# A change to a kernel

A Trainium2 kernel in Tile. Each change is traced through the code before it is run; then its result is given, and at the end why.

## The inputs

From the reference program:

~~~python
D_MODEL = 1024
BATCH = 1
SEQ = 1024
DEPTH = 2
GRID_W = 64
CTX_LEN = 256
HEAD_DIM = 64
ATTN_HEADS = 8
ATTN_KV_HEADS = 2
ATTN_GROUP = ATTN_HEADS // ATTN_KV_HEADS
ATTN_WIDTH = ATTN_HEADS * HEAD_DIM
KV_WIDTH = ATTN_KV_HEADS * HEAD_DIM
ATTN_SCALE = HEAD_DIM ** -0.5
Q_BLOCK = 128
ROPE_THETA = 10000.0
HYENA_WIDTH = 256
HYENA_ORDER = 2
SHORT_CONV = 3
FILTER_BANDS = 16
FILTER_EMB = 1 + 2 * FILTER_BANDS
FILTER_HIDDEN = 64
HYENA_TARGET = 1e-2
HYENA_FAST_DECAY_PCT = 0.3
HYENA_SLOW_DECAY_PCT = 1.5
HYENA_MIN_DECAY = math.log(HYENA_TARGET) / HYENA_SLOW_DECAY_PCT
HYENA_MAX_DECAY = math.log(HYENA_TARGET) / HYENA_FAST_DECAY_PCT
GLA_HEADS = 4
GLA_DK = 32
GLA_DV = 64
GLA_K_WIDTH = GLA_HEADS * GLA_DK
GLA_V_WIDTH = GLA_HEADS * GLA_DV
GLA_GATE_RANK = 16
GLA_GATE_TAU = 16.0
GLA_CHUNK = 64
MIX_WIDTH = ATTN_WIDTH + HYENA_WIDTH + GLA_V_WIDTH
FFN_HIDDEN = -(-8 * D_MODEL // (3 * 256)) * 256
N_MOD = 6
NORM_EPS = 1e-6
IN_WIDTH = sum(IN_SPLITS)
~~~

The reference program's inputs, by name, type and shape:

~~~text
x: float32 [1, 1024, 1024]
c: float32 [1, 1024]
ctx: float32 [1, 256, 1024]
c_ctx: float32 [1024]
ada_w: float32 [2, 1024, 6144]
ada_b: float32 [2, 6144]
norm1_g: float32 [2, 1024]
w_in: float32 [2, 1024, 2336]
q_norm_g: float32 [2, 64]
k_norm_g: float32 [2, 64]
hy_conv_w: float32 [2, 3, 768]
hy_conv_b: float32 [2, 768]
filt_w1: float32 [2, 33, 64]
filt_b1: float32 [2, 64]
filt_w2: float32 [2, 64, 64]
filt_b2: float32 [2, 64]
filt_w3: float32 [2, 64, 1024]
filt_freq: float32 [2, 64]
hy_bias: float32 [2, 2, 256]
gla_gate_w: float32 [2, 2, 16, 128]
gla_gate_b: float32 [2, 2, 128]
out_norm_g: float32 [2, 1024]
w_out: float32 [2, 1024, 1024]
norm2_g: float32 [2, 1024]
ffn_w1: float32 [2, 1024, 2816]
ffn_w3: float32 [2, 1024, 2816]
ffn_w2: float32 [2, 2816, 1024]
final_norm_g: float32 [1024]
~~~

## The kernel

This version passes the check below. Parts that the changes do not touch are left out, as marked.

~~~python
import math
from contextlib import ExitStack
import numpy as np
import concourse.bass as bass
import concourse.tile as tile
from concourse import mybir
F32 = mybir.dt.float32
F32R = mybir.dt.float32r
BF16 = mybir.dt.bfloat16
U32 = mybir.dt.uint32
AF = mybir.ActivationFunctionType
ALU = mybir.AluOpType
AX = mybir.AxisListType
P = 128
D = 1024
KC = D // P
NLAT, NCTX = 1024, 256
NTOK = NLAT + NCTX
BLK = [(0, 512), (512, 512), (1024, 256)]
DEPTH = 2
HID = 2816
NHC = HID // P
EPS = 1e-6
TWO_PI = 2.0 * math.pi
MAGIC = 1.5 * 2.0 ** 23
C_Q, C_K, C_V, C_HY, C_GQ, C_GK, C_GV, C_GR, C_GF = 0, 512, 640, 768, 1536, 1664, 1792, 2048, 2304
R_ADAB, R_N1, R_N2, R_CW, R_CB, R_HB, R_GB, R_ON, R_END = 0, 48, 56, 64, 82, 88, 92, 94, 102
def _round12(a):
    b = np.asarray(a, np.float32).view(np.uint32).astype(np.uint64)
    b = (b + 0x7FF + ((b >> 12) & 1)) & ~np.uint64(0xFFF)
    return b.astype(np.uint32).view(np.float32)
def _hilo(m):
    m = np.asarray(m, np.float64)
    hi = _round12(m.astype(np.float32))
    lo = _round12((m - hi).astype(np.float32))
    return hi, lo
def _pk(m):
    t, k = m.shape
    return np.stack([x.reshape(t // P, P, k).transpose(1, 0, 2).reshape(P, -1) for x in _hilo(m)])
# ... lines 40 to 55 left out
    def half(L):
        k, s = np.arange(L // 2), np.arange(L // 2)
        return np.cos(np.pi * (2 * k[None] + 1) * (2 * s[:, None] + 1) / (2 * L))
# ... lines 59 to 88 left out
OFF = {}
# ... lines 90 to 93 left out
DFT_W = _o
HYB = {1024: 6, 512: 4, 256: 8, "my": 6, "spec": 3, "t": 2}
class Builder:
    def __init__(self, tc, A, out, dbg=None):
        self.tc, self.nc, self.A, self.out = tc, tc.nc, A, out
        self.dbg = dbg or {}
        self.uid = 0
        self.epoch, self.sines = None, []
    def nm(self, s):
        self.uid += 1
        return f"{s}_{self.uid}"
    def dump(self, name, ap):
        if name in self.dbg:
            self.nc.sync.dma_start(out=self.dbg[name], in_=ap)
    def pool(self, name, bufs=1, **kw):
        return self.tc.tile_pool(name=self.nm(name), bufs=bufs, **kw)
    def t(self, pool, shape, dt, tag, bufs=None):
        kw = {} if bufs is None else {"bufs": bufs}
        return pool.tile(shape, dt, name=self.nm(tag), tag=tag, **kw)
    def ps(self, role=None):
        role = self.role if role is None else role
        if role is None:
            role = self.cyc[self.nps % len(self.cyc)]
            self.nps += 1
        banks = self.banks[role]
        self.turn[role] = (self.turn[role] + 1) % len(banks)
        return self.psum.tile([P, 512], F32, name=self.nm("ps"), tag=f"ps{banks[self.turn[role]]}", bufs=1)
    def roles(self, *banks):
        self.banks, self.turn = banks, [-1] * len(banks)
    def act_table(self, name):
        if self.epoch is not None:
            self.epoch.__exit__(None, None, None)
        ins = self.nc.scalar.preload_act_table_set(name)
        self.tc.keep_in_program_order(ins)
        for i in self.sines:
            self.tc.add_manual_dep(ins.ins, i.ins.name,
                                   mybir.DependencyInfo(mybir.DependencyClass.NoSync, mybir.DependencyReason.DATA), reason="sine")
        self.sines = []
        self.epoch = self.tc.issue_after(getattr(ins, "ins", ins))
        self.epoch.__enter__()
    def mm(self, out, w, x, start, stop, **kw):
        self.nc.tensor.matmul(out, w, x, start=start, stop=stop, **kw)
    def mm3(self, out, w, x, start, stop, **kw):
        self.mm(out, w[0], x[0], start, False, **kw)
        self.mm(out, w[0], x[1], False, False, **kw)
        self.mm(out, w[1], x[0], False, stop, **kw)
    def tr(self, out, in_, n=P):
        self.nc.tensor.transpose(out, in_, self.ident[:n, :n])
    def lo(self, eng, out, x, hi):
        eng.tensor_tensor(out=out, in0=x, in1=hi.bitcast(F32), op=ALU.subtract)
# ... lines 144 to 156 left out
    def setup(self, es):
# ... lines 158 to 160 left out
        self.psum = es.enter_context(tc.tile_pool(name="psum", bufs=8, space=bass.MemoryType.PSUM))
        self.const = es.enter_context(tc.tile_pool(name="const", bufs=1, side="right"))
        self.dram = es.enter_context(tc.tile_pool(name="dram", bufs=1, space=bass.MemoryType.DRAM))
# ... lines 164 to 199 left out
    def vectors(self, vp, silb, ahead):
        nc, A = self.nc, self.A
        for srcs in ((("c", None, 8), ("c_ctx", None, 8)),
# ... lines 203 to 227 left out
            for n, dst, cnt in srcs:
                if dst is not None:
                    o = ps[:, at[n]:at[n] + 2 * cnt].rearrange("p (l c) -> p l c", l=2)
                    nc.vector.tensor_scalar_mul(self.vecs[:, :, dst:dst + cnt], o, -0.5 if n == "out_norm_g" else 1.0)
    def ada_bias(self, l, part, c0, n):
        r = R_ADAB + part * 8 + c0 // P
        m = part * 8 + c0 // P
        return self.mod[l][:, m:m + n, :], self.vec[l][:, r:r + n].unsqueeze(2).to_broadcast([P, n, 2])
    def ada_raw(self, l, part, k, wp):
        raw = self.t(wp, [P, D], F32, "ada", 6)
        self.ada_last = self.nc.sync.dma_start(out=raw, in_=self.A["ada_w"][l, k * P:(k + 1) * P, part * D:(part + 1) * D])
        return raw
# ... lines 240 to 272 left out
        def finish():
            ps = self.ps(1)
            for w in range(2):
                self.mm(ps[64 * w:64 * w + 64], self.ones[:, :64], acc[w], True, True)
            rows = self.t(wp, [P, 512], F32, "nacc", 1)[:65]
            nc.scalar.copy(rows, ps[:65])
            ps = self.ps(1)[:, :4 * 65].rearrange("p (m r) -> p m r", m=4)
            for m in range(4):
                self.tr(ps[:, m], rows[:, m * P:(m + 1) * P], 65)
            out, bias = self.ada_bias(l, part, c0, 4)
            nc.vector.tensor_tensor(out=out, in0=ps[:, :, 0:65:64], in1=bias, op=ALU.add)
        return finish
    def norm_scale(self, l, which):
        nc = self.nc
        sc = self.mod[l][:, (1 if which == 1 else 4) * 8:(1 if which == 1 else 4) * 8 + 8, :]
        g = self.vec[l][:, (R_N1 if which == 1 else R_N2):(R_N1 if which == 1 else R_N2) + 8]
        a = self.t(self.const, [P, 8, 2], F32, f"nsc{l}{which}")
        nc.vector.tensor_scalar(out=a, in0=sc, scalar1=-0.5, scalar2=-0.5, op0=ALU.mult, op1=ALU.add)
        nc.vector.tensor_tensor(out=a, in0=a, in1=g.unsqueeze(2).to_broadcast([P, 8, 2]), op=ALU.mult)
        return a
# ... lines 293 to 308 left out
    def inv_rms(self, ps, m, tp):
        nc = self.nc
        r = self.t(tp, [P, 4], F32, "nrs", 3)[:, :m]
        nc.vector.tensor_scalar(out=r, in0=ps, scalar1=EPS, scalar2=None, op0=ALU.add)
        nc.gpsimd.tensor_tensor(out=r, in0=r, in1=self.mh[:, :m], op=ALU.pow)
        return r
    def spread(self, r, n, tp):
        dg = self.t(tp, [P, 4, P], F32, "nsq", 2)[:, :n // P]
        for j in range(n // P):
            self.nc.vector.tensor_scalar(out=dg[:, j], in0=self.ident, scalar1=r[:, j:j + 1], scalar2=-2.0, op0=ALU.mult, op1=ALU.mult)
        ps = self.ps(1)[:, :n]
        self.mm(ps, self.ones, dg.rearrange("p j t -> p (j t)"), True, True)
        return ps
# ... lines 322 to 335 left out
    def load_w(self, src, n=P, wp=None, raws=None, lo_eng=None):
        nc = self.nc
        raw = self.t(raws or self.wp, [P, KC, P], F32, "raw", 1)
        nc.sync.dma_start(out=raw[:, :, :n], in_=src.rearrange("(k p) c -> p k c", p=P))
        if wp:
            hl = self.t(wp, [P, 2, KC, P], F32R, "hl", 1)
        else:
            self.nhl = 1 - self.nhl
            hl = self.hl[:, self.nhl * 2048:self.nhl * 2048 + 2048].rearrange("p (s k c) -> p s k c", s=2, k=KC)
        self.split(raw[:, :, :n], hl[:, 0, :, :n], hl[:, 1, :, :n], lo_eng)
        return hl
    def split(self, raw, hi, lo, lo_eng=None):
        self.nc.scalar.copy(hi, raw)
        self.lo(lo_eng or self.nc.gpsimd, lo, raw, hi)
# ... lines 350 to 352 left out
        def load(tci):
            src = A["x"][0, tci * P:(tci + 1) * P] if tci < 8 else A["ctx"][0, (tci - 8) * P:(tci - 7) * P]
            x = self.t(xp, [P, D], F32, "x", 4)
            nc.sync.dma_start(out=x, in_=src)
            return x
# ... lines 358 to 416 left out
    def load_dft(self, hp):
        dft = self.t(hp, [P, 2, DFT_W], F32R, "dft", 1)
        for c0, c1 in ((0, OFF["n512"]), (OFF["n512"], DFT_W)):
            for s in range(2):
                self.nc.gpsimd.dma_start(out=dft[:, s, c0:c1], in_=self.A["c_dft"][s][:, c0:c1])
        return dft
    def filter_body(self, l, kinds, fp):
        nc, A = self.nc, self.A
        def pg():
            return self.t(fp, [P, 1024], F32, "pg", 4)
        X = self.t(fp, [P, NTOK], F32R, "X", 1)
# ... lines 428 to 434 left out
        def times(job):
            order, hf, kind, W1, W2 = job
            n, t0 = (NLAT, 0) if kind == "l" else (NCTX, NLAT)
            win = pg()
# ... lines 439 to 470 left out
        def spectra(job, levels):
            order, hf, kind = job[:3]
            dst, q = (self.sp_d[l] if kind == "l" else self.spc_d)[order, hf], 0
            rot = self.rot
            for group in self.groups(levels):
# ... lines 476 to 501 left out
        prev = None
        for order in range(2):
            W1 = self.t(fp, [P, 512], F32R, "W1", 1)
            W2 = self.t(fp, [64, 512], F32R, "W2", 1)
            wr = pg()[:, 0:512]
            for i in range(2):
                nc.sync.dma_start(out=wr[64 * i:64 * i + 64], in_=A["filt_w3"][l][:, order * 512:order * 512 + 512])
            nc.scalar.copy(W1, wr)
            self.lo(nc.vector, W2, wr[0:64], W1[0:64])
            for hf in range(2):
                for kind in kinds:
                    job = (order, hf, kind, W1, W2)
                    self.cyc = (0,)
                    levels = times(job)
                    if not prev:
                        dft = self.load_dft(fp)
                    self.cyc = (1,)
# ... lines 519 to 529 left out
        def ahead():
            yield next(x)
            for k in range(6):
                yield raws.append(self.ada_raw(0, 1, k, sp))
# ... lines 534 to 558 left out
    def phase1(self, l):
        nc, A = self.nc, self.A
        last = l == DEPTH - 1
        W = A["w_in"][l]
        with ExitStack() as es:
# ... lines 564 to 572 left out
            else:
                es.push(self.upc)
                for b, (o, n) in enumerate(BLK):
                    u.append(self.norm1_u[b])
                    if not (last and b == 2):
                        for k in range(KC):
                            nc.sync.dma_start(out=self.h_d[k][:, o:o + n], in_=self.h[b][:, k, :])
# ... lines 580 to 590 left out
            def fm(c0, blocks, evict, n=P, hl=None):
                hl = hl or self.load_w(W[:, c0:c0 + n], n)
                for b in blocks:
                    ps = self.ps()[:n, :BLK[b][1]]
                    for k in range(KC):
                        self.mm3(ps, (hl[:, 0, k, :n], hl[:, 1, k, :n]), (u[b][:, 0, k, :], u[b][:, 1, k, :]), k == 0, k == KC - 1)
                    evict(b, ps)
# ... lines 598 to 601 left out
            for m in range(6):
# ... lines 603 to 606 left out
                def ev(b, ps, x=x):
                    nc.scalar.copy(x[:, pos[b]:pos[b] + BLK[b][1]], ps)
                if l and m < 2:
                    hls.append((self.load_w(W[:, C_HY + m * P:C_HY + m * P + P]), ev))
                    if m == 0:
# ... lines 612 to 627 left out
                def evr(b, ps, g=g, e=e):
                    o, n = BLK[b]
                    gb = g[:, o:o + n]
                    self.log_sigmoid(e[:, o:o + n], gb, ps)
                    nc.scalar.activation(gb, gb, AF.Exp)
                    nc.vector.tensor_tensor(out=gb, in0=ps, in1=gb, op=ALU.mult)
# ... lines 634 to 637 left out
                def evqk(b, ps, x=x, scale=scale):
                    o, n = BLK[b]
                    nc.scalar.activation(x[:, o:o + n], ps, AF.Copy, scale=scale)
# ... lines 641 to 665 left out
    def convolved(self, m, x, tp, v, last):
        nc = self.nc
        y = self.t(tp, [P, NTOK], F32, "cy", 1)
        for s0, d0, n in ((0, 0, NLAT), (NLAT + 2, NLAT, NCTX))[:1 if last else 2]:
            yy = y[:, d0:d0 + n]
            nc.gpsimd.tensor_scalar(out=yy, in0=x[:, s0:s0 + n], scalar1=v[:, R_CW + m:R_CW + m + 1],
                                    scalar2=v[:, R_CB + m:R_CB + m + 1], op0=ALU.mult, op1=ALU.add)
            for tap in (1, 2):
                nc.vector.scalar_tensor_tensor(out=yy, in0=x[:, s0 + tap:s0 + tap + n],
                                               scalar=v[:, R_CW + tap * 6 + m:R_CW + tap * 6 + m + 1], in1=yy,
                                               op0=ALU.mult, op1=ALU.add)
            nc.sync.dma_start(out=self.hy_d[m][:, d0:d0 + n], in_=yy)
    def open_w(self):
        self.wpc = self.pool("wts", 1, reuse_waits="tile")
        self.wp = self.wpc.__enter__()
        self.hl = self.t(self.wp, [P, 2 * 2048], F32R, "hl", 1)
        self.nhl = 0
    def close_w(self):
        self.wpc.__exit__(None, None, None)
    def open_u0(self):
        self.u0p = self.pool("u0", 1, reuse_waits="tile")
        self.up0 = self.u0p.__enter__()
    def norm1(self, l, b, r, up):
        w = 0 if b < 2 else 1
        u = self.norm1_u[b] = self.t(up if b else self.up0, [P, 2, KC, BLK[b][1]], F32R, f"u{b}")
        self.norm_u(self.h[b], u, self.n1a[:, :, w], self.mod[l][:, 0:8, w], r, self.aux, (1, 3, 5, 7))
# ... lines 692 to 706 left out
    def tm(self, u, hl, n, tci):
        b, o = min(tci // 4, 2), (tci % 4) * P
        ps = self.ps()[:, :n]
        for k in range(KC):
            x = (u[b][:, 0, k, o:o + P], u[b][:, 1, k, o:o + P])
            self.mm(ps, x[0], hl[:, 0, k, :n], k == 0, False)
            self.mm(ps, x[0], hl[:, 1, k, :n], False, False)
            self.mm(ps, x[1], hl[:, 0, k, :n], False, k == KC - 1)
        return ps
    def log_sigmoid(self, e, out, ps, m=None, b=None):
        nc = self.nc
        nc.scalar.activation(e, ps, AF.Abs, bias=0.0 if b is None else b)
        nc.scalar.activation(e, e, AF.Exp, scale=-1.0)
        nc.scalar.activation(e, e, AF.Ln, bias=1.0)
        if b is None:
            nc.vector.scalar_tensor_tensor(out=out, in0=ps, scalar=0.0, in1=e, op0=ALU.min, op1=ALU.subtract)
        else:
            nc.vector.tensor_scalar(out=m, in0=ps, scalar1=b, scalar2=0.0, op0=ALU.add, op1=ALU.min)
            nc.vector.tensor_tensor(out=out, in0=m, in1=e, op=ALU.subtract)
    def gla_prep(self, l, last, gv, tp, u):
# ... lines 727 to 757 left out
        for d in range(2):
# ... lines 759 to 764 left out
            G = self.t(tp, [P, NTOK], F32, "t5", 3)
# ... lines 766 to 781 left out
            E = self.t(tp, [P, NTOK], F32, "t5", 3)
# ... lines 783 to 788 left out
    def qkv(self, l, last, W, tp, u):
# ... lines 790 to 825 left out
        def feature_major(xs, dst, c0):
            n = len(xs) * P
            ps = self.ps()[:, :n]
            for j, x in enumerate(xs):
                self.tr(ps[:, j * P:(j + 1) * P], x)
            f = self.t(tp, [P, 512], F32, "hf")[:, :n]
            nc.scalar.copy(f, ps)
            nc.scalar.dma_start(out=dst[:, c0 * P:c0 * P + n], in_=f)
        hl, n = self.load_tm([W[:, C_K:C_K + 256]])
        V = self.t(tp, [P, 10, P], F32, "V", 1)
# ... lines 836 to 856 left out
    def headnorm(self, tp, o, chunk, b0, n, l, v=None, gate=None, q=None):
        nc = self.nc
        y = self.t(tp, [P, 512], F32, "hyo")[:, :n]
        if gate is not None:
            nc.gpsimd.tensor_tensor(out=y, in0=o, in1=gate, op=ALU.mult)
        if v is None:
# ... lines 863 to 867 left out
        else:
            r = self.rsqrt(tp, v, n, "hr")
        nc.vector.scalar_tensor_tensor(out=y, in0=y if gate is not None else o, scalar=self.vec[l][:, R_ON + chunk:R_ON + chunk + 1], in1=r, op0=ALU.mult, op1=ALU.mult)
        (q or nc.sync).dma_start(out=self.y_d[chunk][:, b0:b0 + n], in_=y)
    def attn_kv(self, ap, kvh):
# ... lines 873 to 885 left out
    def attn_q(self, ap, h, ops, b):
# ... lines 887 to 895 left out
        Z = self.zt[self.nz % 4]
# ... lines 897 to 912 left out
    def attn_o(self, ap, ops, b, Q):
# ... lines 914 to 916 left out
        X = self.ps(2)[:, :n]
# ... lines 918 to 940 left out
    def attention(self, l, last, ap, np_):
# ... lines 942 to 945 left out
        def queries(i):
            if i >= len(jobs):
                return None
            kvh, pr, b = jobs[i]
            if kvh not in ops:
                ops[kvh] = self.attn_kv(ap, kvh)
            return [self.attn_q(ap, kvh * 4 + pr * 2 + j, ops[kvh], b) for j in range(2)]
        Q = queries(0)
        yield
        for i, (kvh, pr, b) in enumerate(jobs):
# ... lines 956 to 958 left out
            Q = nxt
# ... lines 960 to 971 left out
    def hyena(self, l, last, hp, np_, dp):
        nc = self.nc
        self.nmy = self.hyb["my"]
        def load(n, t0, hf):
            z = self.t(hp, [P, n], F32, f"sg{n}", self.hyb[n])
            nc.sync.dma_start(out=z, in_=self.hy_d[hf][:, t0:t0 + n])
            return z
# ... lines 979 to 981 left out
        def job(kind, n, t0, hf):
            z = zs.pop(0) if zs else load(n, t0, hf)
            for order in range(2):
                yield from self.hyena_conv(l, kind, n, t0, order, hf, z, dft, hp)
            for o in range(0, n, 512):
                m = min(512, n - o)
                self.headnorm(np_, z[:, o:o + m], 4 + hf, t0 + o, m, l)
        for kind, n, t0 in [("l", NLAT, 0)] + ([] if last else [("c", NCTX, NLAT)]):
            jobs = [job(kind, n, t0, hf) for hf in range(2)]
            while jobs:
                jobs = [j for j in jobs if next(j, self) is not self]
    def halves(self, s, L, tile):
        nc = self.nc
        d, c = tile(L), tile(L)
        nc.gpsimd.tensor_tensor(out=c, in0=s[:, 0:L], in1=s[:, L:2 * L], op=ALU.add)
        nc.vector.tensor_tensor(out=d, in0=s[:, 0:L], in1=s[:, L:2 * L], op=ALU.subtract)
        return d, c
    def fold(self, f, d, L, cyc):
        nc = self.nc
        h = L // 2
        a, b = d[:, 0:h], d[:, h:L]
        if cyc:
            nc.vector.tensor_tensor(out=f[:, 0:h], in0=a, in1=b[:, ::-1], op=ALU.add)
            nc.vector.tensor_tensor(out=f[:, h:L], in0=a, in1=b[:, ::-1], op=ALU.subtract)
        else:
            nc.vector.tensor_tensor(out=f[:, 0:h], in0=a, in1=b[:, ::-1], op=ALU.subtract)
            nc.vector.tensor_tensor(out=f[:, h:L], in0=a[:, ::-1], in1=b, op=ALU.add)
    def mat(self, dft, nm, i, c0, w, cols):
        o = OFF[nm] + i * w + c0
        return dft[:, 0, o:o + cols], dft[:, 1, o:o + cols]
    def groups(self, levels):
        return [[x] for x in levels[:-2]] + [levels[-2:]]
    def transform(self, group, dft, hp):
# ... lines 1015 to 1028 left out
        for c in range(0, len(chunks), 2):
# ... lines 1030 to 1040 left out
            yield [(L, k) for L, k, f in chunks[c:c + 2]], ps
    def hyena_conv(self, l, kind, n, t0, order, hf, z, dft, hp):
        nc = self.nc
        spec = (self.sp_d[l] if kind == "l" else self.spc_d)[order, hf]
        def sig(L):
            return self.t(hp, [P, L], F32, f"sg{L}", self.hyb[L])
# ... lines 1047 to 1120 left out
        xg = sig(n)
        nc.sync.dma_start(out=xg, in_=self.hy_d[2 + 2 * order + hf][:, t0:t0 + n])
        c = outs.pop()[1]
        while len(outs) > 1:
# ... lines 1125 to 1129 left out
        L, o = outs.pop()
        hb = self.vec[l][:, R_HB + order * 2 + hf:R_HB + order * 2 + hf + 1]
        nc.vector.tensor_tensor(out=o[:, :n], in0=o[:, :n], in1=c[:, :n], op=ALU.add)
        nc.vector.scalar_tensor_tensor(out=z, in0=z, scalar=hb, in1=o[:, :n], op0=ALU.mult, op1=ALU.add)
        nc.vector.tensor_tensor(out=z, in0=z, in1=xg, op=ALU.mult)
        yield
    def gla(self, l, last, gp, np_):
# ... lines 1137 to 1148 left out
        for d in range(2):
            order = [8, 9] + list(range(8)) if d == 0 else [9, 8] + list(range(7, -1, -1))
            S = None
            for i, c in enumerate(order):
                if S is not None:
                    b = self.gsc[:, d, order[i - 1]:order[i - 1] + 1]
                    nc.scalar.activation(st[d][:, c], S, AF.Copy, scale=b)
                if i == 9:
# ... lines 1157 to 1169 left out
                S = S2
# ... lines 1171 to 1182 left out
                hs = slice(32 * h, 32 * h + 32)
                ps = self.ps()
                for i in range(2):
                    for d in range(2):
                        x = slice((c0 + i) * P, (c0 + i + 1) * P)
                        self.mm(ps[:, (2 * i + d) * P:(2 * i + d + 1) * P], k[d][hs, x], q[d][hs, x], True, True)
                nc.vector.copy_predicated(a[h].rearrange("p i d t -> p (i d t)"), mk.rearrange("p i d t -> p (i d t)"), ps)
            jc = c0 % 4
            for pr in range(2):
                po = self.ps()
                for i in range(2):
                    c = c0 + i
                    o = po[:, i * P:(i + 1) * P]
                    ds = [d for d in range(2) if c != 8 + d]
                    for d in ds:
                        for j in range(2):
                            hs = slice(64 * pr + 32 * j, 64 * pr + 32 * j + 32)
                            self.mm(o[64 * j:64 * j + 64], st[d][hs, c], q[d][hs, c * P:(c + 1) * P], d == ds[0], False)
                    for d in range(2):
                        for j in range(2):
                            h = 2 * pr + j
                            self.mm(o[64 * j:64 * j + 64], v[:, c, h * 64:h * 64 + 64], a[h][:, i, d], False, d == 1)
                nc.scalar.copy(ot[:, pr, jc * P:(jc + 2) * P], po[:, :2 * P])
            if jc == 2 or c0 == 8:
                b0, n = (c0 - jc) * P, (jc + 2) * P
                for pr in range(2):
                    g = self.t(gp, [P, 512], F32, "gate", 2)[:, :n]
                    nc.sync.dma_start(out=g, in_=self.gr_d[pr][:, b0:b0 + n])
                    self.headnorm(np_, ot[:, pr, :n], 6 + pr, b0, n, l, gate=g, q=nc.gpsimd if c0 == (6 if last else 8) else None)
                ot = self.t(gp, [P, 2, 512], F32, "ot", 1)
                yield
    def phase2(self, l):
        last = l == DEPTH - 1
        with ExitStack() as es:
            ap = es.enter_context(self.pool("attn1", side="right", reuse_waits="tile"))
            npa = es.enter_context(self.pool("hna", 2, side="right", reuse_waits="tile"))
            self.role = 3
            self.hyb = HYB
            self.roles((0, 1, 2), (3, 4), (5,), (6, 7))
            with (self.pool("hn", 1, side="right", reuse_waits="tile") as np_, self.pool("dft", 1, reuse_waits="tile") as dp,
                  self.pool("hy", 1, reuse_waits="tile") as hp):
                self.hyena(l, last, hp, np_, dp)
            self.open_w()
            np_ = es.enter_context(self.pool("hng", 2, side="right", reuse_waits="tile"))
            with self.pool("gla", 1, reuse_waits="tile") as gp:
                for _ in self.gla(l, last, gp, np_):
                    pass
            self.role = None
            for _ in self.attention(l, last, ap, npa):
                pass
            self.role = None
        self.atp.__exit__(None, None, None)
        self.roles((6, 7, 0, 1, 2, 3), (4, 5))
        self.cyc = (0,)
    def phase34(self, l):
        nc, A = self.nc, self.A
        last = l == DEPTH - 1
        blks = [0, 1] if last else [0, 1, 2]
        self.open_u0()
        self.auxp = self.pool("aux", 1, side="right", reuse_waits="tile")
        aux = self.aux = self.auxp.__enter__()
        nc.gpsimd.memset(self.t(aux, [P, 16], F32, "even", 1), 0.0)
        self.hpool = self.pool("h", 1, side="right", reuse_waits="tile")
        hp = self.hpool.__enter__()
        h0c = self.pool("h0", 1, side="right", reuse_waits="tile")
        h0 = h0c.__enter__()
        self.h = [self.t(hp if b else h0, [P, KC, n], F32, f"h{b}") for b, (o, n) in enumerate(BLK)]
        u, r, fin, a = {}, {}, None, None
        ada = [(l, part, i) for part in (4, 3) for i in range(2)] if l == 0 else []
        def norm2(b, up):
            w, n = 0 if b < 2 else 1, BLK[b][1]
            u[b] = self.t(up, [P, 2, KC, n], F32R, f"u{b}")
            self.norm_u(self.h[b], u[b], a[:, :, w], self.mod[l][:, 24:32, w], self.spread(r[b], n, aux), aux, (1, 3, 5, 7))
        def ada_next():
            nonlocal fin
            if fin:
                fin()
            fin = self.ada_dve(*ada.pop(0), aux) if ada else None
        ys = {}
        def mixed(b, yp, yr):
            o, n = BLK[b]
            for k in range(KC):
                raw = self.t(yr, [P, 512], F32, "yr", 4)[:, :n]
                ld = nc.sync.dma_start(out=raw, in_=self.y_d[k][:, o:o + n])
                y = self.t(yp, [P, 2, n], F32R, f"y{b}", 8)
                self.split(raw, y[:, 0], y[:, 1], nc.vector)
                ys[b, k] = y
            with self.tc.issue_after(ld.ins):
                for k in range(KC):
                    nc.sync.dma_start(out=self.h[b][:, k, :], in_=self.h_d[k][:, o:o + n])
        with self.pool("y", reuse_waits="tile") as yr:
            mixed(0, yr, yr)
            for m in self.w_out(l, [0], ys, yr):
                if m in (1, 5):
                    ada_next()
            yc = self.pool("y1", reuse_waits="tile")
            yp = yc.__enter__()
            for b in blks[1:]:
                mixed(b, yp, yr)
            for m in self.w_out(l, blks[1:], ys, yr):
                if m == 0:
                    self.act_table("silu_and_others")
                if m < 3:
                    ada_next()
                if m == (0 if last else 3):
                    a = self.norm_scale(l, 2)
                    for k in range(KC):
                        r[0] = self.square(self.h[0], k, BLK[0][1], aux, r.get(0))
                    norm2(0, self.up0)
            yc.__exit__(None, None, None)
        nt = NLAT if last else NTOK
        usc = self.pool("us", 1, reuse_waits="tile")
        us = usc.__enter__()
        B = {n: self.t(us, [P, 2, 4, 512], F32R, n) for n in ("T3", "T4", "B22", "T1", "T2")}
        B["B11"], B["B21"] = u[0][:, :, 0:4], u[0][:, :, 4:8]
        if not last:
            ada = [(l, 5, i) for i in range(2)] + [(l + 1, p, i) for p in range(6) for i in range(2)]
        for k in range(KC):
            r[1] = self.square(self.h[1], k, 512, aux, r.get(1))
        h0c.__exit__(None, None, None)
        sums = self.norm_sums(B, a[:, :, 0], self.mod[l][:, 24:32, 0], self.spread(r[1], 512, aux), aux, us if last else None)
        def context():
            for k in range(KC):
                r[2] = self.square(self.h[2], k, NCTX, aux, r.get(2))
            norm2(2, us)
            return u[2]
        order = self.up(l, B, sums, None if last else context, aux, ada_next, not last)
        usc.__exit__(None, None, None)
        self.roles((6, 7, 0, 1, 2, 3), (4, 5))
        self.cyc = (0,)
        with ExitStack() as es:
            if not last:
                self.upc = self.pool("u", reuse_waits="tile")
                up = self.upc.__enter__()
            self.hpool = self.pool("h", 1, reuse_waits="tile")
            hp = self.hpool.__enter__()
            self.h = [self.t(hp, [P, KC, n], F32, f"h{b}") for b, (o, n) in enumerate(BLK)]
            wp = es.enter_context(self.pool("w4", 1, side="right", reuse_waits="tile"))
            gp = es.enter_context(self.pool("g", 2, side="right", reuse_waits="tile"))
            fp = es.enter_context(self.pool("fin", 2, side="right", reuse_waits="tile")) if last else None
            if last:
                self.fdg = self.t(fp, [P, KC, P], F32, "fdg", 1)
                for k in range(KC):
                    nc.gpsimd.tensor_scalar(out=self.fdg[:, k], in0=self.ident, scalar1=self.fng[:, k:k + 1], scalar2=0.0, op0=ALU.mult, op1=ALU.add)
            self.norm1_u, norm1 = {}, None
            w2s, gs = {}, {}
            def load(j):
                m = order[j // 2] + j % 2
                raw = self.t((self.wp, wp)[m % 2], [P, KC, P], F32, "raw", 1)
                nc.sync.dma_start(out=raw.rearrange("p a b -> p (a b)"), in_=A["ffn_w2"][l][m * P:(m + 1) * P, :])
                i = j % (4 if last else 3)
                x = (0, None, None, 1)[i] if last else (1, None, 0)[i]
                if x is None:
                    w2s[m] = self.t(wp, [P, 2, KC, P], F32R, "w2", 2 if last else 1)
                else:
                    w2s[m] = self.hl[:, x * 2048:x * 2048 + 2048].rearrange("p (s k c) -> p s k c", s=2, k=KC)
                self.split(raw, w2s[m][:, 0], w2s[m][:, 1])
                gs[m] = self.t(gp, [P, 2, nt], F32R, f"g{j % ng}", 1)
                hn = nt // 2
                for i in range(2):
                    graw = self.t(gp, [P, hn], F32, "graw", 4 if last else 3)
                    ld = nc.sync.dma_start(out=graw, in_=self.g_d[m][:, i * hn:(i + 1) * hn])
                    self.split(graw, gs[m][:, 0, i * hn:(i + 1) * hn], gs[m][:, 1, i * hn:(i + 1) * hn])
                return ld
            ng = 4 if last else 3
            for j in range(0, NHC, 2):
                p, end = order[j // 2], j == NHC - 2
                load(j)
                ld = load(j + 1)
                if j == 0:
                    with self.tc.issue_after(ld.ins):
                        for b in blks:
                            o, n = BLK[b]
                            for k in range(KC):
                                nc.sync.dma_start(out=self.h[b][:, k, :], in_=self.h_d[k][:, o:o + n])
                if end and not last:
                    self.n1a = self.norm_scale(l + 1, 1)
                rngs = [(b, 0, BLK[b][1]) for b in blks]
                if end and last:
                    rngs = [(0, 0, 512), (1, 0, 256), (1, 256, 256)]
                for b, s, n in rngs:
                    o = BLK[b][0] + s
                    w, r = 0 if b < 2 else 1, None
                    for k in range(KC):
                        if k == 2 and norm1:
                            self.norm1(l + 1, *norm1, up)
                            norm1 = None
                        ps = self.ps()[:, :n]
                        for m in (p, p + 1):
                            self.mm3(ps, (w2s[m][:, 0, k], w2s[m][:, 1, k]), (gs[m][:, 0, o:o + n], gs[m][:, 1, o:o + n]),
                                     m == p, m > p)
                        h = self.h[b][:, k, s:s + n]
                        nc.vector.scalar_tensor_tensor(out=h, in0=ps, scalar=self.mod[l][:, 40 + k, w:w + 1], in1=h,
                                                       op0=ALU.mult, op1=ALU.add)
                        if end:
                            r = self.square(self.h[b][:, :, s:s + n], k, n, aux, r)
                    if end and last:
                        self.finish(b, s, n, r, fp)
                    elif end:
                        norm1 = b, self.spread(r, n, aux)
                if not last and j < 14:
                    ada_next()
            if norm1:
                self.norm1(l + 1, *norm1, up)
        if last:
            self.hpool.__exit__(None, None, None)
            self.auxp.__exit__(None, None, None)
            self.u0p.__exit__(None, None, None)
            self.close_w()
    def norm_sums(self, B, scale, shift, r, tp, tp2):
        nc = self.nc
        def block(k):
            x = self.h[1][:, k, :]
            nc.vector.scalar_tensor_tensor(out=x, in0=x, scalar=scale[:, k:k + 1], in1=r, op0=ALU.mult, op1=ALU.mult)
            nc.scalar.activation(x, x, AF.Identity, bias=shift[:, k:k + 1])
            return x
        def put(name, k, x):
            self.split(x, B[name][:, 0, k], B[name][:, 1, k], nc.vector)
        def part(name, i, k):
            return B[name][:, i, k].bitcast(F32)
        t1, t2 = [], []
        for k in range(4):
            x = block(k)
            for i in range(2):
                nc.vector.tensor_tensor(out=x, in0=x, in1=part("B11", i, k), op=ALU.subtract)
            put("T1", k, x)
            t1.append(x)
        yield
        for k in range(4):
            x = block(k + 4)
            put("B22", k, x)
            t2.append(self.t(tp2, [P, 512], F32, f"T2f{k}", 1) if tp2 else x)
            nc.vector.tensor_tensor(out=t2[k], in0=x, in1=t1[k], op=ALU.subtract)
            put("T2", k, t2[k])
        yield
        for k in range(4):
            z = self.t(tp, [P, 512], F32, "acc", 2)
            nc.vector.tensor_tensor(out=z, in0=t2[k] if tp2 else part("T2", 0, k), in1=part("B11", 0, k), op=ALU.subtract)
            if not tp2:
                nc.vector.tensor_tensor(out=z, in0=z, in1=part("T2", 1, k), op=ALU.add)
            nc.vector.tensor_tensor(out=z, in0=z, in1=part("B11", 1, k), op=ALU.subtract)
            put("T3", k, z)
        yield
        for k in range(4):
            z = self.t(tp, [P, 512], F32, "acc", 2)
            nc.vector.tensor_tensor(out=z, in0=part("B21", 0, k), in1=t2[k] if tp2 else part("T2", 0, k), op=ALU.subtract)
            if not tp2:
                nc.vector.tensor_tensor(out=z, in0=z, in1=part("T2", 1, k), op=ALU.subtract)
            nc.vector.tensor_tensor(out=z, in0=z, in1=part("B21", 1, k), op=ALU.add)
            put("T4", k, z)
        yield
    def up(self, l, B, sums, context_tokens, aux, ada_next, nada):
        nc, A = self.nc, self.A
        self.roles((6,), (4, 5), (7,), (0,), (1,), (2,), (3,))
        self.cyc = (1,)
        bank = lambda w, x: self.ps({"a": (0, 4), "b": (2, 5), "d": (3, 6)}[x][w])
        wp = self.pool("pre", 1, side="right", reuse_waits="tile")
        wpc, wp = wp, wp.__enter__()
        extra, ahead, uc = 1, True, None
        nring = 0
        def ring():
            nonlocal nring
            i = nring % (4 + extra)
            nring += 1
            if i < 4:
                return self.hl[:, i * 1024:(i + 1) * 1024].rearrange("p (s k c) -> p s k c", s=2, k=4)
            return self.t(wp, [P, 2, 4, P], F32R, "hs", extra)
        def parts(a, eng=None):
            x = ring()
            self.split(a, x[:, 0], x[:, 1], eng)
            return x
        def tile(n=512, tag="c", bufs=6):
            return self.t(wp, [P, 512], F32, tag, 4 if ahead else bufs)[:, :n]
        def product(ps, a, b, start, more=False):
            for k in range(4):
                self.mm3(ps, (a[:, 0, k], a[:, 1, k]), (b[:, 0, k], b[:, 1, k]), start and k == 0, k == 3, skip_group_check=True)
        def store(m, b, g):
            o, n = BLK[b]
            nc.scalar.dma_start(out=self.g_d[m][:, o:o + n], in_=g)
        def gated(m, b, x, y):
            nc.scalar.activation(x, x, AF.Silu)
            nc.vector.tensor_tensor(out=x, in0=x, in1=y, op=ALU.mult)
            store(m, b, x)
        def load(p, halves=(0, 1)):
            W = []
            for src in (A["ffn_w1"], A["ffn_w3"]):
                x = {}
                for i in halves:
                    raw = self.t((self.wp, wp)[min(len(W) + i, 1)], [P, KC, P], F32, "raw", 1 if ahead or not len(W) + i else 3)
                    nc.sync.dma_start(out=raw, in_=src[l][:, (p + i) * P:(p + i + 1) * P].rearrange("(k p) c -> p k c", p=P))
                    x[("A11", "A21")[i]], x[("A12", "A22")[i]] = raw[:, 0:4], raw[:, 4:8]
                W.append(x)
            return W
        def first(p, W, hl, odd=0):
            a, m1, c = [], [], []
            for w in range(2):
                bk = bank(w, "b")
                hl[w]["A12"] = parts(W[w]["A12"])
                product(bk, hl[w]["A12"], B["B21"], True)
                hl[w]["A11"] = parts(W[w]["A11"])
                a.append(bank(w, "d" if odd else "a"))
                product(a[w], hl[w]["A11"], B["B11"], True)
                m1.append(tile())
                nc.scalar.copy(m1[w], a[w])
                c.append(tile() if ahead else m1[w])
                nc.vector.tensor_tensor(out=c[w], in0=bk, in1=m1[w], op=ALU.add)
                if ahead:
                    nc.scalar.dma_start(out=self.m_d[p // 2][w], in_=m1[w])
            gated(p, 0, *c)
            return a
        pre = list(range(0, 6, 2))
        for i, p in enumerate(pre):
            first(p, load(p, (0,)), [{}, {}], i % 2)
            if i < 2:
                next(sums)
        if context_tokens:
            uc = context_tokens()
        wpc.__exit__(None, None, None)
        self.hpool.__exit__(None, None, None)
        wpc = self.pool("up", 1, side="right", reuse_waits="tile")
        wp = wpc.__enter__()
        extra, ahead, nring = 2 if uc is not None else 3, False, 0
        places = {n: (k, b) for n, k, b in (("raw", [P, KC, P], 3), ("hs", [P, 2, 4, P], extra), ("c", [P, 512], 6), ("S", [P, 512], 4))}
        held = [self.t(wp, k, F32R if n == "hs" else F32, n, b) for n, (k, b) in places.items()]
        for x in held:
            nc.gpsimd.memset((x if len(x.shape) == 2 else x[:, 0] if len(x.shape) == 3 else x[:, 0, 0])[:, 0:2].bitcast(F32), 0.0)
        order = [*range(len(pre) * 2, NHC, 2), *pre]
        for p in order:
            W = load(p)
            eng = nc.vector if p == order[0] else None
            def summed(w, out, x, y, op):
                z = tile(512, "S", 4).rearrange("p (k c) -> p k c", k=4)
                nc.vector.tensor_tensor(out=z, in0=W[w][x], in1=W[w][y], op=op)
                W[w][out] = z
            d, s2, s5 = ([None, None] for _ in range(3))
            hl, m1 = [{}, {}], None
            if p not in pre:
                a = first(p, W, hl)
            else:
                m1 = [self.t(aux, [P, 512], F32, "s", 2) for _ in range(2)]
                for w in range(2):
                    nc.sync.dma_start(out=m1[w], in_=self.m_d[p // 2][w])
                a = [bank(0, "a"), bank(1, "a")]
            def context(m, x, y):
                if uc is None:
                    return
                ps = []
                for w in range(2):
                    ps.append(self.ps()[:, :NCTX])
                    for k in range(KC):
                        v = hl[w][x if k < 4 else y]
                        self.mm3(ps[w], (v[:, 0, k % 4], v[:, 1, k % 4]), (uc[:, 0, k], uc[:, 1, k]), k == 0, k == KC - 1)
                g = tile(NCTX)
                nc.scalar.activation(g, ps[0], AF.Silu)
                nc.vector.tensor_tensor(out=g, in0=ps[1], in1=g, op=ALU.mult)
                store(m, 2, g)
            if p in pre and uc is not None:
                for m, x in ((p, ("A11", "A12")), (p + 1, ("A21", "A22"))):
                    for w in range(2):
                        for n in x:
                            hl[w][n] = parts(W[w][n])
                    context(m, *x)
            elif p != order[0]:
                context(p, "A11", "A12")
            for w in range(2):
                summed(w, "S1", "A21", "A22", ALU.add)
                d[w] = bank(w, "d")
                product(d[w], parts(W[w]["S1"], eng), B["T1"], True)
                s5[w] = tile()
                nc.scalar.copy(s5[w], d[w])
                if m1:
                    nc.vector.tensor_tensor(out=s5[w], in0=s5[w], in1=m1[w], op=ALU.add)
            for w in range(2):
                summed(w, "S2", "S1", "A11", ALU.subtract)
                product(a[w], parts(W[w]["S2"], eng), B["T2"], bool(m1))
                s2[w] = tile()
                if m1:
                    nc.vector.tensor_tensor(out=s2[w], in0=a[w], in1=m1[w], op=ALU.add)
                else:
                    nc.scalar.copy(s2[w], a[w])
            next(sums, None)
            for w in range(2):
                summed(w, "S4", "A12", "S2", ALU.subtract)
                product(d[w], parts(W[w]["S4"], eng), B["B22"], False)
                nc.vector.tensor_tensor(out=s2[w], in0=d[w], in1=s2[w], op=ALU.add)
            gated(p, 1, s2[0], s2[1])
            next(sums, None)
            for w in range(2):
                summed(w, "S3", "A11", "A21", ALU.subtract)
                product(a[w], parts(W[w]["S3"], eng), B["T3"], False)
                nc.vector.tensor_tensor(out=s5[w], in0=a[w], in1=s5[w], op=ALU.add)
            gated(p + 1, 1, s5[0], s5[1])
            for w in range(2):
                hl[w]["A22"] = parts(W[w]["A22"])
                product(a[w], hl[w]["A22"], B["T4"], False)
            if m1:
                c = [tile(), tile()]
                for w in range(2):
                    nc.vector.tensor_tensor(out=c[w], in0=a[w], in1=m1[w], op=ALU.add)
                gated(p + 1, 0, *c)
            else:
                g = tile()
                nc.scalar.activation(g, a[0], AF.Silu)
                nc.vector.tensor_tensor(out=g, in0=a[1], in1=g, op=ALU.mult)
                store(p + 1, 0, g)
            if uc is not None and p == order[0]:
                for w in range(2):
                    for n in ("A12", "A11"):
                        hl[w][n] = parts(W[w][n])
                context(p, "A11", "A12")
                for w in range(2):
                    hl[w]["A22"] = parts(W[w]["A22"])
            if uc is not None and p not in pre:
                for w in range(2):
                    hl[w]["A21"] = parts(W[w]["A21"])
                context(p + 1, "A21", "A22")
            if nada and p != order[0] and p not in pre[1:]:
                ada_next()
        wpc.__exit__(None, None, None)
        return order
    def w_out(self, l, blks, ys, yp):
        nc = self.nc
        for m in range(8):
            hl = self.load_w(self.A["w_out"][l][:, m * P:(m + 1) * P], raws=yp if m % 2 else None)
            for b in blks:
                n, w = BLK[b][1], 0 if b < 2 else 1
                ps = self.ps()[:, :n]
                for k in range(KC):
                    self.mm3(ps, (hl[:, 0, k], hl[:, 1, k]), (ys[b, k][:, 0], ys[b, k][:, 1]), k == 0, k == KC - 1)
                h = self.h[b][:, m, :]
                nc.vector.scalar_tensor_tensor(out=h, in0=ps, scalar=self.mod[l][:, 16 + m, w:w + 1], in1=h,
                                               op0=ALU.mult, op1=ALU.add)
                nc.scalar.dma_start(out=self.h_d[m][:, BLK[b][0]:BLK[b][0] + n], in_=h)
            yield m
    def finish(self, b, s, n, r, tp):
        nc = self.nc
        o = BLK[b][0] + s
        for j in range(n // P):
            ot = self.t(tp, [P, D], F32, "ot")
            for g in range(2):
                ps = self.ps()
                for k in range(4):
                    self.mm(ps[:, k * P:(k + 1) * P], self.h[b][:, 4 * g + k, s + j * P:s + (j + 1) * P], self.fdg[:, 4 * g + k], True, True)
                if g:
                    nc.vector.tensor_scalar(out=ot[:, g * 512:(g + 1) * 512], in0=ps, scalar1=r[:, j:j + 1], scalar2=None, op0=ALU.mult)
                else:
                    nc.scalar.activation(ot[:, g * 512:(g + 1) * 512], ps, AF.Copy, scale=r[:, j:j + 1])
            nc.sync.dma_start(out=self.out[0, o + j * P:o + (j + 1) * P], in_=ot)
    def build(self):
        with ExitStack() as es:
            self.act_table("silu_and_others")
            self.setup(es)
            self.hpool = self.pool("h", 1, side="right")
            for l in range(DEPTH):
                self.phase1(l)
                self.phase2(l)
                self.phase34(l)
            self.epoch.__exit__(None, None, None)
_INS = ["x", "c", "ctx", "c_ctx", "ada_w", "ada_b", "norm1_g", "w_in", "q_norm_g", "k_norm_g", "hy_conv_w", "hy_conv_b",
        "filt_w1", "filt_b1", "filt_w2", "filt_b2", "filt_w3", "filt_freq", "hy_bias", "gla_gate_w", "gla_gate_b",
        "out_norm_g", "w_out", "norm2_g", "ffn_w1", "ffn_w3", "ffn_w2", "final_norm_g"]
def kernel(**inputs):
    import concourse.bacc as bacc
    from concourse.bass_utils import run_bass_kernel_spmd
    nc = bacc.Bacc("TRN2", target_bir_lowering=False, num_devices=1)
    arrays, A = {}, {}
    data = {n: np.ascontiguousarray(inputs[n]) for n in _INS}
    data.update({n: np.ascontiguousarray(a) for n, a in _consts().items()})
    for n, a in data.items():
        arrays[f"in_{n}"] = a
        A[n] = nc.dram_tensor(f"in_{n}", a.shape, mybir.dt.from_np(a.dtype), kind="ExternalInput").ap()
    out = nc.dram_tensor("out_0", (1, NLAT, D), F32, kind="ExternalOutput").ap()
    with tile.TileContext(nc, schedule_with_timeline_sim=True) as tc:
        Builder(tc, A, out).build()
    r = run_bass_kernel_spmd(nc, [arrays], core_ids=[0])
    return r.results[0]["out_0"]
~~~

## The check

Each version is built for the chip and then run in the instruction-level simulator with its race detector on. The run must end, and the outputs must be finite and agree with the reference within bounds. A version can fail by a data race, a semaphore race, a deadlock, NaN or inf, wrong values, a read of memory that it has not written, or a refusal by the build. The simulator fills memory that was never written with NaN and refuses most reads of bytes that still belong to an earlier tile. Tile gives a tile its slot at its first write; tiles of one tag take their slots in the order in which the code first writes them, while other ready work may be reordered; a deadlock over slots is found when the kernel is built.

## Change 1, to the kernel above

~~~diff
--- before.py
+++ after.py
@@ -1596,7 +1596,7 @@
                 for w in range(2):
                     hl[w]["A21"] = parts(W[w]["A21"])
                 context(p + 1, "A21", "A22")
-            if nada and p != order[0] and p not in pre[1:]:
+            if nada and p != order[0] and p not in pre:
                 ada_next()
         wpc.__exit__(None, None, None)
         return order
~~~

### Trace

1. The diff has one hunk, in `up`. The guard on `ada_next()` goes from `p not in pre[1:]` to `p not in pre`. It alters how often that closure runs. Through the closure it touches `ada`, `fin`, the "acc", "nsq" and "nacc" tags, bank role 1, and the `self.mod` columns written by `finish`. No shape or printed tile request is edited.

2. Trips of `up`. With NHC = 22, `pre = [0, 2, 4]` and `order = [6, 8, 10, 12, 14, 16, 18, 20, 0, 2, 4]`. The old guard fires at 8 through 20 (seven trips) and at 0, so eight calls. The new guard fires only at 8 through 20, so seven. For l = 1, `nada` is `not last` = False, so there are no calls in either version.

3. What a call does: `if fin: fin()`, then `fin = self.ada_dve(*ada.pop(0), aux) if ada else None`. Each call completes the job begun by the previous one and begins the next. N jobs therefore need N + 1 calls.

4. First list, l = 0: `(4, 3)` by two halves gives four jobs. `w_out` over block 0 calls at m = 1 and 5; the second calls at m = 0, 1, 2. Five calls complete four jobs and leave `fin` None before `norm_scale(l, 2)` at m = 3. This part is unaffected.

5. Second list, l = 0: `[(l, 5, i) ...] + [(l + 1, p, i) ...]` is 2 + 12 = 14 jobs, indices 0 to 13, and needs 15 calls. The phase after `up` calls under `if not last and j < 14`, that is j = 0, 2, ..., 12: seven calls. Before the change this is 8 + 7 = 15, exactly enough. After it, 7 + 7 = 14.

6. Are layer 0's own columns late? The seven calls in `up` begin jobs 0 to 6 and complete 0 to 5. Jobs 0 and 1 are layer 0's part 5, so `self.mod[l][:, 40 + k, w:w + 1]` of l = 0 is written in program order before the first pair reads it. Jobs 2 to 5 are layer 1's parts 0 and 1, complete before `norm_scale(l + 1, 1)` and `norm1`. Both closed.

7. The end of the list: call 8 (j = 0) completes job 6 and begins job 7; call 14 (j = 12) completes job 12 and begins job 13, `(1, 5, 1)`. At j = 14, 16, 18 and 20 the guard `j < 14` blocks the call. Does anything else run that last `fin`? It is a local of `phase34`, reset by `u, r, fin, a = {}, {}, None, None` on the next entry. For l = 1, `ada` is `[]`, so the calls in `w_out` find no `fin` and no job. The closure for job 13 is lost.

8. What it would have written: `out, bias = self.ada_bias(l, part, c0, 4)`, then a `tensor_tensor` into `out`, which is `self.mod[l][:, m:m + n, :]` with `m = part * 8 + c0 // P`. The line turning i into c0 is in the omitted part of `ada_dve`. Two halves of four columns cover part 5, columns 40 to 47, so job 13 is four of those, 44 to 47 if i = 1 is the upper half. `finish` holds the only printed write into `mod`; its allocation in `setup` is omitted.

9. Who reads these columns? In `phase34(1)`, `scalar=self.mod[l][:, 40 + k, w:w + 1]` runs for k = 0 to 7 on blocks 0 and 1, from the first pair on. For four values of k the scalar was never written. The result goes into `h`, which `square` sums for the final norm, and `finish` multiplies it into `self.out`. NaN in four of eight feature chunks would reach the row sums and so every output column.

10. Do slots jam? Job 13's accumulators are written and not read by its `finish`; a release waits only for accessors that exist. One fewer role-1 use leaves fewer tiles, not a cycle. Dropping the call at p = 0 moves the "nsq" loads later by one trip, and Tile orders those tiles by their accesses. No hang is visible.

11. Weighing: the missing last completion is a certain loss on any schedule, independent of timing. No memset of `mod` is printed, and its bytes were never written, so the simulator's fill is NaN there, and it shows as NaN in `h` and the output during layer 1's last phase. A refusal of the read as unwritten is the neighbouring outcome; finite wrong values would need an unseen initial write. The forecast is a failure by NaN.

Verdict before the run: it produces NaN or inf (chance of passing: 3 in 100).

### Result

The version read memory that it had not written, or went out of bounds.

~~~text
RuntimeError: Attempt to read data for sbuf tensor mod1_12_80 (id: 17) accessed memory that's uninitialized
~~~

## Trying a fix

Step 7 found this fault: job 13 is begun at `j = 12` and its `fin` never runs. The message's `mod1_12_80` is likely `self.mod[1]`, read at step 9's unwritten columns. The repair supplies a fifteenth `ada_next()` in layer 0's down-projection loop, after the seven left in `up`.

~~~diff
--- before.py
+++ after.py
@@ -1381,5 +1381,5 @@
                     elif end:
                         norm1 = b, self.spread(r, n, aux)
-                if not last and j < 14:
+                if not last and j < 16:
                     ada_next()
             if norm1:
~~~

The loop now calls at j = 0 to 14, eight times, so 7 + 8 = 15 calls complete all 14 jobs. The call at j = 14 finds `ada` empty and only runs `fin`, on role 1, banks 4 and 5, before layer 1 begins. No new tag or size appears. The remaining risk is the later loads and transposes meeting slots of `aux` in left-out lines of `ada_dve`; earlier calls already use the same pattern there. Chance of passing: 93 in 100.

The patched version passed the check.

The run confirms that the fifteenth call at `j = 14` suffices and that `ada_dve`'s left-out lines raise no slot conflict in `aux`; the patched version was not run on a chip. It cures the fault and keeps the change: `up` still makes seven calls, and the eighth in the later loop takes over the dropped one. An `ada_next()` after that loop could also have run the last `fin`.

## Why change 1 failed

A closure that finishes its job only in the following call needs one call more than there are jobs, summed over every site. The passing kernel was protected by the call at p = 0 in `up`, which made the sum exact. The rule comes from the code and the message. A chip would be harmed (not run): the code would scale by whatever the unwritten bytes held.

The trace in hindsight. The outcome was the one that step 11 named as neighbouring: its "it shows as NaN in `h` and the output" is false, because the simulator refused the read itself. Step 7 decided the case and holds.

Step 10's "One fewer role-1 use" is also false: `finish` calls `self.ps(1)` twice, so one lost closure drops at least two. Its "later by one trip" holds only for calls 9 to 14: call 8, which begins job 7, moves from the end of the trip of `p = 0` to the end of the trip of `j = 0`, past those of `p = 2` and `p = 4`.

The counts of steps 2, 4 and 5 hold when recounted.

Step 8 rested on left-out lines for c0 and for the allocation of `mod`. The message settles the doubt about an unseen initial write for the bytes read; the c0 mapping stays open.

To carry over. Where a software-pipelined closure finishes job n in call n + 1, a change to any guard on its calls needs the calls summed over all sites and compared with jobs plus one, and each reader of a job's output placed after the call that finishes that job.
